# A change to a kernel

A Trainium2 kernel in raw Bass. Each change is traced through the code before it is run; then its result is given, and at the end why.

## The inputs

From the reference program:

~~~python
D_MODEL = 1024
BATCH = 1
SEQ = 256
DEPTH = 2
GRID_W = 64
CTX_LEN = 256
D_MIX = D_MODEL
HEAD_DIM = 64
CONV_CH = D_MIX // 4
CONV_K = 3
ATT_HEADS = D_MIX // 2 // HEAD_DIM
ATT_KV_HEADS = 2
ATT_GROUP = ATT_HEADS // ATT_KV_HEADS
WINDOW = 128
BLOCK = 128
GLA_HEADS = D_MIX // 4 // HEAD_DIM
GLA_DK = HEAD_DIM
GLA_DV = HEAD_DIM
GLA_RANK = 16
GLA_NORMALIZER = 16.0
GLA_CHUNK = 32
D_FF = ((8 * D_MODEL + 3 * 256 - 1) // (3 * 256)) * 256
N_MOD = 6
ROPE_BASE = 10000.0
EPS = 1e-6
COL_SIZES = (CONV_CH, CONV_CH, CONV_CH,
             ATT_HEADS * HEAD_DIM, ATT_KV_HEADS * HEAD_DIM, ATT_KV_HEADS * HEAD_DIM,
             GLA_HEADS * GLA_DK, GLA_HEADS * GLA_DK, GLA_HEADS * GLA_DV, GLA_HEADS * GLA_DV,
             2 * GLA_RANK)
N_IN = sum(COL_SIZES)
COL_SPLITS = tuple(int(v) for v in np.cumsum(COL_SIZES)[:-1])
N_MEM = 256
MLSTM_HEADS = 4
MLSTM_HEAD_DIM = D_MODEL // 16
MLSTM_WIDTH = MLSTM_HEADS * MLSTM_HEAD_DIM
MLSTM_CHUNK = 64
MLSTM_CONV = 4
def setup_inputs(seed=0):
    out = dict(first_inputs(seed))
    for name, value in second_inputs(seed + 1).items():
        if name != "x":
            out[name + "_2"] = value
    return out
def setup_inputs(seed=0):
    import zlib
    import numpy as np
    out = dict(_drawn_inputs(seed))
    spreads = {}
    factors = {'attn_sink': 3.886,
     'gla_norm_g': 3.989,
     'mlstm_b_i_2': 51.435,
     'conf_ln_b_2': 3.094,
     'norm_xattn_w_2': 3.54,
     'norm_final_w_2': 8.481,
     'mlstm_norm_w_2': 3.621}
    for name, (base, spread) in spreads.items():
        noise = np.random.default_rng([zlib.crc32(name.encode()), seed]).standard_normal(out[name].shape)
        drawn = base * np.exp(spread * noise) if base else spread * noise
        out[name] = __import__('jax').numpy.asarray(drawn.astype(out[name].dtype))
    for name, factor in factors.items():
        out[name] = (out[name] * factor).astype(out[name].dtype)
    return out
~~~

## The kernel

This version passes the check below. Parts that the changes do not touch are left out, as marked.

~~~python
from contextlib import ExitStack
import numpy as np
import concourse.bass as bass
from concourse import mybir
F32 = mybir.dt.float32
F32R = mybir.dt.float32r
U8 = mybir.dt.uint8
ALU = mybir.AluOpType
ACT = mybir.ActivationFunctionType
AX = mybir.AxisListType
P = 128
D = 1024
KT = D // P
T = 256
TT = T // P
EPS = 1e-6
DEPTH = 2
FF = 2816
FT = FF // P
HD = 64
N_EXP = 8
PIECE = 2048
SLOTS = 6
SPLITS = 3
AHEAD = 2
FFN_PIECES = FT + 2 * FT // 4
MOD_PIECES = 6 * D // 256
EARLY = 8
NEG = -1.0e30
# ... lines 30 to 32 left out
def vector_columns():
    at, n = {}, 0
    for layer in range(DEPTH):
        for name, width in B1_COLS.items():
            at[name, layer] = (n, n + width)
            n += width
    for layer in range(DEPTH):
# ... lines 40 to 57 stand in the diff
        def sb(name, shape, dt=F32, over=None):
            n = int(np.prod(shape[1:])) * (1 if dt == U8 else 4)
            at = place[over] if over else place["at"]
            if not over:
                place[name] = at
                place["at"] += -(-n // 32) * 32
            return nc.alloc_sbuf_tensor_at(name, shape, dt, offset=at)
        xT = sb("xT", [P, KT, 2 * T])
# ... lines 66 to 69 left out
        a_hi = sb("a_hi", [P, KT, 2 * T], F32R)
        Z = sb("Z", [P, FT * 2 * T])
        Zr = sb("Zr", [P, FT * 2 * T], F32R, over="Z")
        tok = sb("tok", [P, 4 * 384])
        ring = sb("ring", [P, SLOTS, PIECE])
        ring_lo = sb("ring_lo", [P, SLOTS, PIECE], F32R, over="ring")
        ring_hi = sb("ring_hi", [P, SPLITS, PIECE], F32R)
        cst = sb("cst", [P, N_CONST])
        vec = sb("vec", [P, N_VEC])
        lvl_mask = sb("lvl_mask", [P, 2 * LEVELS, P], U8)
# ... lines 80 to 87 stand in the diff
        psum = ctx.enter_context(nc.psum_tensor("psum", [P, 8, 512], F32))
        bank = [psum[:, i, :] for i in range(8)]
# ... lines 90 to 92 left out
        def const(name, lo=0, hi=None):
            a, b = CONST[name]
            return cst[:, a + lo:(b if hi is None else a + hi)]
        def v(name, layer=0, lo=0, hi=None):
            a, b = VEC[name, layer]
            return vec[:, a + lo:(b if hi is None else a + hi)]
        sems, seen = {}, {}
        def sem(name):
            if name not in sems:
                sems[name] = ctx.enter_context(nc.semaphore(name))
            return sems[name]
        def await_next(e, name, n=1):
            k = seen[e.engine, name] = seen.get((e.engine, name), 0) + n
            e.wait_ge(sem(name), k)
# ... lines 107 to 110 left out
        def link(e, ins):
            name = f"own_{str(e.engine).split('.')[-1]}"
            ins.then_inc(sem(name), 1)
            await_next(e, name)
        def phase_end(e):
            me = {nc.tensor.engine: "pe", nc.scalar.engine: "act", nc.vector.engine: "dve"}[e.engine]
            e.drain().then_inc(sem(f"phase_{me}"), 1)
            for other in ("pe", "act", "dve"):
# ... lines 119 to 145 stand in the diff
                ins.then_inc(sem(last_of), 1)
            elif stream["release"]:
                ins.then_inc(sem("piece_used"), 1)
                stream["release"] = False
            return ins
# ... lines 151 to 154 left out
        def pe_products(pe, groups, ready, who=None, between=lambda g: None):
            counts = {"act": base(pe, "product_out_act"), "dve": base(pe, "product_out_dve")}
            ends = []
            for g, (terms, rows_, n, _, held) in enumerate(groups):
# ... lines 159 to 163 left out
                for k, (stationary, moving) in enumerate(terms):
                    if g == 0:
                        await_next(pe, ready)
                    for i, (w, a) in enumerate(((hi, 0), (hi, 1), (lo, 0))):
                        last = k == len(terms) - 1 and i == 2
                        mm(pe, bank[g % 4][:, 0:n], stationary(w, a), moving(w, a), start=k == 0 and i == 0, stop=last,
                           last_of=f"product_in_{whose(g, who)}" if last else None)
# ... lines 171 to 174 left out
                ends.append((w, counts[w]))
# ... lines 176 to 185 stand in the diff
                await_next(e, f"product_in_{me}")
                for ev in evs:
                    if ev[0] == "copy":
                        _, out, scale, a, b = ev
# ... lines 190 to 220 left out
        def token_major(outs, first=0, lo=0, n=256, held="new"):
# ... lines 222 to 229 left out
        def pe_norm(pe, n0, n1):
            for k in range(KT):
# ... lines 232 to 240 stand in the diff
            act.activation(rs, rs, ACT.Exp, scale=-0.5).then_inc(sem("inverse_rms"), 1)
            for k in range(KT if split else 0):
                await_next(act, "normed")
                for a, b, gain, shift in segments:
                    if shift is not None:
                        ins = act.activation(hT[:, k, a:b], hT[:, k, a:b], ACT.Identity, bias=shift(k))
                if segments[0][3] is not None:
                    link(act, ins)
                act.activation(a_hi[:, k, n0:n1], hT[:, k, n0:n1], ACT.Copy).then_inc(sem("h_rounded"), 1)
        def dve_norm(dve, n0, n1, segments, split=True):
            def rest(k):
                await_next(dve, "h_rounded")
                dve.tensor_tensor(h_lo[:, k, n0:n1], hT[:, k, n0:n1], a_hi[:, k, n0:n1].bitcast(F32),
                                  ALU.subtract).then_inc(sem("h_split"), 1)
# ... lines 255 to 273 left out
                                  ALU.subtract).then_inc(sem("mix_split"), 1)
        THREE = ((0, 0), (0, 1), (1, 0))
        def hid(f, part, of=None):
# ... lines 277 to 323 left out
        def dve_ffn(dve, run, off, gains):
# ... lines 325 to 334 left out
            for j in range(FT // 2):
# ... lines 336 to 339 left out
                for q in range(4 * half, 4 * half + 4):
                    dve.wait_ge(sem("down"), run * 8 + q + 1)
                    ps, x = bank[4 + q % 4][:, 0:T], xT[:, q, off:off + T]
                    dve.scalar_tensor_tensor(x, ps, gains(q), x, ALU.mult, ALU.add).then_inc(sem("down_added"), 1)
# ... lines 344 to 350 stand in the diff
                if i < n:
                    u = units[i]
# ... lines 353 to 370 left out
                if i >= MIX:
# ... lines 372 to 375 left out
                    lo, hi = u["rows"]
                    for b, vt in enumerate(u["v"]):
# ... lines 378 to 386 stand in the diff
                if i < n:
                    u = units[i]
# ... lines 389 to 407 left out
                if i >= MIX:
                    u, j = units[i - MIX], i - MIX
                    act.wait_ge(sem("mixed"), mx + j + 1)
# ... lines 411 to 419 stand in the diff
                if i < n:
# ... lines 421 to 435 left out
                if i >= 1:
# ... lines 437 to 449 left out
                    elif u["sink"] is not None:
# ... lines 451 to 456 stand in the diff
            link(dve, dve.tensor_scalar(t, z, -1.0, None, ALU.mult))
# ... lines 458 to 462 left out
        def b1_groups(layer):
            n = 2 * T if layer == 0 else T
            zt = lambda i, b=n: Zt[:, i, 0:b]
            g = []
            for j, tiles in enumerate(((0, 1), (2, 3), (4, 5))):
                g += feature_major([zt(i) for i in tiles], 0, n)
            for tiles in ((6, 7), (8, 9)):
                g += feature_major([zt(i) for i in tiles], 0, n, HD ** -0.5)
            g += feature_major([zt(10, 2 * T)], 0, 2 * T)
            g += token_major([tok[:, t * 384:t * 384 + P] for t in range(4)], 0, P, P, "same")
            g += feature_major([zt(11), zt(12)], 0, n, HD ** -0.5)
            g += feature_major([zt(13, 2 * T), zt(14, 2 * T)], 0, 2 * T)
            g += token_major([tok[:, t * 384 + P:(t + 1) * 384] for t in range(4)])
            g += feature_major([zt(15), zt(16)], 0, n)
            g += feature_major([lrT(0), lrT(1)], 0, 2 * T, rows_=16)
            return g
# ... lines 479 to 560 stand in the diff
                     (lambda k, s=s: modT[:, layer, 24 * which + k, s:s + 1])) for s in range(n // T)]
            return segs
# ... lines 563 to 577 left out
                dve.tensor_tensor(t, bank[j % 4][:, 0:T], const("sin"), ALU.mult).then_inc(sem("rotated_read"), 1)
                link(dve, dve.tensor_tensor(z, z, const("cos"), ALU.mult))
# ... lines 580 to 594 left out
        def b1_units(layer):
            units = []
            for s in range(2 if layer == 0 else 1):
                for h in range(8):
                    g, t = divmod(h, 4)
                    r0 = g * HD
                    for q in range(TT):
                        tq = s * T + q * P
                        keys = (0, 2 * T) if s == 0 else (T, 2 * T)
                        nk = keys[1] - keys[0]
                        if s == 0:
                            mask = const("masks", 0, 512) if q == 1 else const("masks", 384, 896)
                        else:
                            mask = const("masks", 128, 384)
                        units.append(dict(apart=None,
                            scores=[(Zt[r0:r0 + HD, 6 + t, tq:tq + P], Zt[r0:r0 + HD, 10, keys[0]:keys[1]], nk)],
                            nk=nk, mask=mask, init=v("sink", layer, h, h + 1), sink=v("sink", layer, h, h + 1),
                            v=[tok[:, b * 384 + g * HD:b * 384 + (g + 1) * HD] for b in range(keys[0] // P, keys[1] // P)],
                            rows=((h % 2) * HD, (h % 2 + 1) * HD),
                            out=mixT[(h % 2) * HD:(h % 2 + 1) * HD, 2 + h // 2, tq:tq + P]))
            return units
# ... lines 616 to 761 left out
        def pe_gla_out(pe, layer):
# ... lines 763 to 765 left out
            for d in range(2):
                for i, t in enumerate(ORDER[d]):
# ... lines 768 to 774 left out
                    elif i > 0:
                        await_next(pe, "state")
                        pe.nop().then_inc(sem("state_used"), 1)
                    if i < 3:
# ... lines 779 to 783 left out
                        for c in range(2):
# ... lines 785 to 790 stand in the diff
                       tok[:, t * 384 + P + h * HD:t * 384 + P + (h + 1) * HD], gA[:, t, h, :],
                       start=False, stop=True, skip_group_check=True, last_of="gla_sum" if h == 3 else None)
            phase_end(pe)
        def act_gla_out(act, layer):
# ... lines 795 to 800 left out
            for d in range(2):
                for i, t in enumerate(ORDER[d][:3]):
# ... lines 803 to 807 left out
                                             bias=gB[d][:, c, edge:edge + 1])
# ... lines 809 to 814 stand in the diff
# ... lines 815 to 821 left out
            for d in range(2):
                for i, t in enumerate(ORDER[d][:3]):
# ... lines 824 to 829 left out
                    for c in range(2):
                        for r in range(2):
                            rr = slice(r * HD, (r + 1) * HD)
                            s = gS[rr, d, c, rr]
                            ins = dve.scalar_tensor_tensor(s, s, gD[rr, d, t, c:c + 1],
                                                           bank[5][rr, c * P + r * HD:c * P + (r + 1) * HD],
                                                           ALU.mult, ALU.add)
# ... lines 837 to 842 stand in the diff
            return n, Z[:, 0:2 * n].rearrange("p (c n) -> p c n", c=2)
# ... lines 844 to 877 left out
        def out_groups(kts, n, gains, per_piece):
            res = []
            for d in range(KT):
                c = d % per_piece
                w_ = per_piece * P
                terms = [((lambda w, _, k=k, c=c: w[:, k * w_ + c * P:k * w_ + (c + 1) * P]),
                          (lambda _, p, k=k: mix(p, k, 0, n))) for k in range(kts)]
                evs = [("resid", xT[:, d, s * T:(s + 1) * T], gains(d, s), s * T, (s + 1) * T) for s in range(n // T)]
                res.append((terms, P, n, evs, "new" if c == 0 else "same"))
            return res
# ... lines 888 to 1014 left out
                dve.tensor_scalar(B[:, j, 0:P], const("strict"), f[0], None, ALU.mult)
# ... lines 1016 to 1020 left out
                    dve.scalar_tensor_tensor(B[:, j, 0:P], const("ident"), i[0], B[:, j, 0:P], ALU.mult, ALU.add)
                    dve.scalar_tensor_tensor(B[:, j, 256:384], const("ident"), i[1], B[:, j, 256:384],
                                             ALU.mult, ALU.add)
# ... lines 1024 to 1204 left out
                dve.tensor_scalar(select[:, t, :], const("iota"), pos, None, ALU.is_equal)
                ins = dve.tensor_scalar(select_w[:, t, :], const("iota"), pos, GT[:, t, e],
                                        ALU.is_equal, ALU.mult)
# ... lines 1208 to 1281 left out
        def dve_expert(dve, pre, r, i, it, following):
            for j in range(PAIRS + 1):
# ... lines 1284 to 1292 left out
                if j >= 1:
                    dve.wait_ge(sem(pre + "_rounded"), r * PAIRS + j)
                    parts = Zr[:, (j - 1) * 4 * P:j * 4 * P].rearrange("p (c u n) -> p c u n", c=2, u=2)
                    dve.tensor_tensor(parts[:, :, 1, :], bank[2 + (j - 1) % 2][:, 0:T].rearrange("p (c n) -> p c n", c=2),
                                      parts[:, :, 0, :].bitcast(F32), ALU.subtract).then_inc(sem(pre + "_hidden"), 1)
                if j == 2:
                    dve_add_scattered(dve, pre, r)
            for j in range(PAIRS):
                split_ahead(dve, "dve", it=it)
                if j == 0:
                    dve_select(dve, pre, r + 1, following)
# ... lines 1304 to 1310 stand in the diff
                for i in range(2):
# ... lines 1312 to 1336 stand in the diff
                stream["release"] = False
# ... lines 1338 to 1340 left out
        def gate_gain(layer, which):
            return lambda d, s: modT[:, layer, 16 + 24 * which + d, s:s + 1]
# ... lines 1343 to 1359 stand in the diff
            for s in range(n_pieces % SLOTS):
                sp.wait_ge(sem("piece_used"), (rounds - 1) * SLOTS + s + 1)
                load(rounds * SLOTS + s, s)
            sp.wait_ge(sem("phase_dve"), EXPERT_PHASES)
            with sp.If(sp.value_load(overflow[0:1, 0:1], min_val=0, max_val=1) > 0):
                again = N_EXP * FFN_PIECES
                with sp.Fori(0, again // SLOTS, 1) as r:
                    for s in range(SLOTS):
                        sp.wait_ge(sem("piece_used"), n_pieces + r * SLOTS + s - SLOTS + 1)
                        load(r * SLOTS + (n_pieces + s - again), (n_pieces + s) % SLOTS)
            sp.nop()
            sp.wait_ge(sem("y_ready"), 1)
            sp.dma_start(y_out, hT[:, :, 0:T]).then_inc(sem("y_stored"), 16)
            sp.wait_ge(sem("y_stored"), 16)
        @block.tensor
        def _(pe):
# ... lines 1376 to 1398 stand in the diff
                if layer == 0:
# ... lines 1400 to 1406 left out
                pe_products(pe, b2_groups(layer), "h_split", B2_WHO)
# ... lines 1408 to 1414 left out
                pe_products(pe, out_groups(KT, T, one, 2), "mix_split", "dve")
                phase_end(pe)
                pe_norm(pe, 0, 2 * T)
                pe_products(pe, x_groups(layer), "h_split")
# ... lines 1419 to 1421 left out
                pe_products(pe, out_groups(4, T, one, 4), "mix_split", "dve")
# ... lines 1423 to 1428 left out
                    pe_products(pe, router_groups(), "h_split")
# ... lines 1430 to 1439 left out
        def _(act):
# ... lines 1441 to 1464 stand in the diff
                if layer == 0:
# ... lines 1466 to 1508 left out
        def _(dve):
# ... lines 1510 to 1534 stand in the diff
                if layer == 0:
# ... lines 1536 to 1583 left out
        def _(pool):
# ... lines 1585 to 1593 stand in the diff
    c["ident"] = np.eye(P)
    c["mean"] = np.full((P, P), 1.0 / D)
    c["head_mean"] = (r[:, None] // HD == r[None, :] // HD) / HD
    c["tri"] = r[:, None] <= r[None, :]
# ... lines 1598 to 1604 stand in the diff
        if m % 32 < 16:
# ... lines 1606 to 1610 left out
    after = np.where(r[None, :] >= r[:, None], 0.0, NEG)
    upto = np.where(r[None, :] <= r[:, None], 0.0, NEG)
# ... lines 1613 to 1630 left out
def by_columns(w, width=256):
    k, n = w.shape
    return w.reshape(k // P, P, n // width, width).transpose(2, 1, 0, 3).reshape(-1, P, PIECE)
def ffn_pieces(gate, up, down):
    g = gate.reshape(KT, P, FT, P).transpose(2, 1, 0, 3)
# ... lines 1636 to 1646 stand in the diff
def rows(x):
    x = np.asarray(x).reshape(1, -1)
    return np.broadcast_to(x, (P, x.shape[1]))
def kernel(**inputs):
    import concourse.bacc as bacc
# ... lines 1652 to 1667 stand in the diff
        w = i["w_in_2"][l]
# ... lines 1669 to 1679 left out
    vec = np.zeros((P, N_VEC), np.float32)
    def put(name, layer, cols):
        a, b = VEC[name, layer]
        vec[:, a:b] = cols
    for l in range(DEPTH):
# ... lines 1685 to 1700 left out
        put("norm_mem", l, columns(i["norm_mem_w_2"][l]))
# ... lines 1702 to 1708 stand in the diff
    consts, level_masks = constants()
    def turned(x):
# ... lines 1711 to 1717 stand in the diff
        A[name] = nc.dram_tensor(f"in_{name}", a.shape, mybir.dt.from_np(a.dtype), kind="ExternalInput").ap()
# ... lines 1719 to 1723 left out
~~~

## The check

Each version is built for the chip and then run in the instruction-level simulator with its race detector on. The run must end, and the outputs must be finite and agree with the reference within bounds. A version can fail by a data race, a semaphore race, a deadlock, NaN or inf, wrong values, a read of memory that it has not written, or a refusal by the build. The simulator fills memory that was never written with NaN and refuses most reads of bytes that still belong to an earlier tile. The race detector takes semaphore waits and drains, with what follows from them, as order. Queue order serves between TensorE's matmuls and transposes, except in the row-tile case below; on another engine it does not order a compute instruction's write after an earlier compute instruction's read, whatever the distance. It also counts as data races, when nothing orders them, two engines on one PSUM bank and 32-partition quadrant, reads included; two matmuls from different row tiles of one tiling mode into one bank and quadrant; and two Pool instructions in which different Q7 cores both read or both write the same 16 partitions, the cores being counted from each operand's start partition. A wait on an engine's compute instruction covers its earlier compute instructions. Most reads of SBUF or PSUM bytes last written under another tensor's name are refused, padding included.

## Change 1, to the kernel above

~~~diff
--- before.py
+++ after.py
@@ -40,18 +40,27 @@
         for name, width in B2_COLS.items():
             at[name, layer] = (n, n + width)
             n += width
-    for name, width in dict(final1=8, final2=8, c=16).items():
+    for name, width in dict(final1=8, final2=8).items():
         at[name, 0] = (n, n + width)
         n += width
     return at, n
 VEC, N_VEC = vector_columns()
 CONST = {}
 N_CONST = 0
-for _name, _w in (("ident", P), ("mean", P), ("head_mean", P), ("tri", P), ("tri_r", P), ("ones", P),
-                  ("strict", P), ("rot", P), ("pair", 2), ("iota", P), ("masks", 7 * P), ("cos", T), ("sin", T)):
+for _name, _w in (("mean", P), ("pair", 2), ("ident", P), ("head_mean", P), ("tri", P), ("tri_r", P), ("ones", P),
+                  ("strict", P), ("rot", P), ("iota", P), ("masks", 7 * P), ("cos", T), ("sin", T)):
     CONST[_name] = (N_CONST, N_CONST + _w)
     N_CONST += _w
 LEVELS = 7
+N_FIRST = CONST["pair"][1]
+MID = 2 * MOD_PIECES - 2 * EARLY
+FIRST_SPLITS = 11
+def stream_kinds():
+    return ["mod"] * EARLY + ["split"] * FIRST_SPLITS + ["mod"] * (MID + EARLY)
+def split_place(s):
+    kinds = stream_kinds()
+    at = [n for n, kind in enumerate(kinds) if kind == "split"]
+    return at[s] if s < len(at) else s - len(at) + len(kinds)
 def build(nc, A, y_out):
     with ExitStack() as ctx:
         place = {"at": -(-nc.sbuf_base // 32) * 32}
@@ -80,8 +89,9 @@
         gate_w = sb("gate_w", [17, DEPTH, 2, 256])
         modT = sb("modT", [P, DEPTH, 48, 2])
         a1 = sb("a1", [P, DEPTH, 2, KT, 2])
-        c_mat = sb("c_mat", [P, KT, 4], F32R)
-        mod_rows = sb("mod_rows", [4, 2, 256])
+        c_in = sb("c_in", [P, KT * 2])
+        c_mat = sb("c_mat", [P, KT, 32])
+        rows_a = sb("rows_a", [P, 16, 256], over="a_hi")
         sc = sb("sc", [P, 96])
         overflow = sb("overflow", [P, 1], mybir.dt.int32)
         assert place["at"] <= nc.sbuf_usable_end
@@ -119,27 +129,35 @@
                 if other != me:
                     await_next(e, f"phase_{other}")
         n_pieces = A["stream"].shape[0]
-        stream = {"n": 0, "release": False}
-        splits = {}
+        stream = {"n": 0, "s": 0, "release": False}
+        splits, wanted = {}, {}
         LOOP = 2 * FFN_PIECES
         def piece_slot(pe, it=0):
+            n, s = stream["n"], stream["s"]
+            stream["n"] += 1
+            stream["s"] += 1
+            pe.wait_ge(sem("piece_split"), s + 1 + it * LOOP)
+            return ring_hi[:, s % SPLITS, :], ring_lo[:, n % SLOTS, :]
+        def whole_slot(pe):
             n = stream["n"]
             stream["n"] += 1
-            pe.wait_ge(sem("piece_split"), n + 1 + it * LOOP)
-            return ring_hi[:, n % SPLITS, :], ring_lo[:, n % SLOTS, :]
-        def split_ahead(e, who, more=1, it=0):
-            more += 0 if who in splits else AHEAD
-            for n in range(splits.get(who, 0), splits.get(who, 0) + more):
-                raw, hi, lo = ring[:, n % SLOTS, :], ring_hi[:, n % SPLITS, :], ring_lo[:, n % SLOTS, :]
+            pe.wait_ge(sem(f"piece_in_{n % SLOTS}"), 16 * (n // SLOTS + 1))
+            return ring[:, n % SLOTS, :]
+        def split_ahead(e, who, more=1, it=0, upto=None):
+            wanted[who] = wanted.get(who, AHEAD) + more
+            end = wanted[who] if upto is None else min(wanted[who], upto)
+            for s in range(splits.get(who, 0), end):
+                n = split_place(s)
+                raw, hi, lo = ring[:, n % SLOTS, :], ring_hi[:, s % SPLITS, :], ring_lo[:, n % SLOTS, :]
                 if who == "act":
                     e.wait_ge(sem(f"piece_in_{n % SLOTS}"), 16 * (n // SLOTS + 1) + it * (16 * LOOP // SLOTS))
-                    if n >= SPLITS:
-                        e.wait_ge(sem("piece_used"), n - SPLITS + 1 + it * LOOP)
+                    if s >= SPLITS:
+                        e.wait_ge(sem("piece_used"), split_place(s - SPLITS) + 1 + it * LOOP)
                     e.activation(hi, raw, ACT.Copy).then_inc(sem("piece_rounded"), 1)
                 else:
-                    e.wait_ge(sem("piece_rounded"), n + 1 + it * LOOP)
+                    e.wait_ge(sem("piece_rounded"), s + 1 + it * LOOP)
                     e.tensor_tensor(lo, raw, hi.bitcast(F32), ALU.subtract).then_inc(sem("piece_split"), 1)
-            splits[who] = splits.get(who, 0) + more
+            splits[who] = end
         def mm(pe, *args, last_of=None, **kw):
             ins = pe.matmul(*args, **kw)
             if last_of:
@@ -176,10 +194,10 @@
                 between(g)
             for w, k in counts.items():
                 seen[pe.engine, f"product_out_{w}"] = k
-        def take_products(e, me, groups, who=None, between=lambda g: None):
+        def take_products(e, me, groups, who=None, between=lambda g: None, upto=None):
             for g, (_, rows_, n, evs, held) in enumerate(groups):
                 if held == "new":
-                    split_ahead(e, me)
+                    split_ahead(e, me, upto=upto)
                 if whose(g, who) != me:
                     between(g)
                     continue
@@ -232,9 +250,12 @@
                 await_next(pe, "squared")
                 mm(pe, bank[0][:, n0:n1], const("mean"), hT[:, k, n0:n1], start=k == 0, stop=k == KT - 1,
                    last_of="mean_square" if k == KT - 1 else None)
-        def act_norm(act, n0, n1, segments, split=True):
+        def act_squares(act, n0, n1):
             for k in range(KT):
                 act.activation(hT[:, k, n0:n1], xT[:, k, n0:n1], ACT.Square).then_inc(sem("squared"), 1)
+        def act_norm(act, n0, n1, segments, split=True, squares=True):
+            if squares:
+                act_squares(act, n0, n1)
             await_next(act, "mean_square")
             rs = mixT[:, 0, n0:n1]
             link(act, act.activation(rs, bank[0][:, n0:n1], ACT.Ln, bias=EPS))
@@ -344,7 +365,7 @@
         BUF, TURN, MIX = 4, 2, 3
         S = [hT[:, i, 0:512] for i in range(BUF)]
         PT = [hT[:, BUF + i, 0:512] for i in range(2)]
-        def pe_attention(pe, units):
+        def pe_attention(pe, units, between=lambda i: None):
             n = len(units)
             s_rd, p_rdy, pt_cp, o_cp = (base(pe, x) for x in ("scores_read", "probs", "probs_turned", "heads_out"))
             for i in range(n + MIX):
@@ -378,9 +399,10 @@
                         last = b == len(u["v"]) - 1
                         mm(pe, bank[4 + j % 2][lo:hi, 0:P], vt, PT[j % 2][:, b * P:(b + 1) * P],
                            start=b == 0, stop=last, last_of="mixed" if last else None)
+                between(i)
             for x in ("scores_read", "probs", "probs_turned", "heads_out"):
                 advance(pe, x, n)
-        def act_attention(act, units):
+        def act_attention(act, units, between=lambda i: None):
             n = len(units)
             nm, td, mx = (base(act, x) for x in ("neg_max", "turned", "mixed"))
             for i in range(n + MIX):
@@ -411,9 +433,10 @@
                     lo, hi = u["rows"]
                     act.activation(u["out"], bank[4 + j % 2][lo:hi, 0:P], ACT.Copy)\
                        .then_inc(sem("heads_out"), 1)
+                between(i)
             for x in ("neg_max", "turned", "mixed"):
                 advance(act, x, n)
-        def dve_attention(dve, units):
+        def dve_attention(dve, units, between=lambda i: None):
             n = len(units)
             so, ex, td = (base(dve, x) for x in ("scores", "exps", "turned"))
             for i in range(n + 1):
@@ -451,6 +474,8 @@
                         link(dve, dve.tensor_tensor(den, den, sc[:, col + 3:col + 4], ALU.add))
                     link(dve, dve.reciprocal(sc[:, col + 5:col + 6], den))
                     dve.tensor_scalar(Sj, Sj, sc[:, col + 5:col + 6], None, ALU.mult).then_inc(sem("probs"), 1)
+                between(i)
+            between(n + 1)
             for x in ("scores", "exps", "turned"):
                 advance(dve, x, n)
         def dve_log_sigmoid_a(dve, z, t):
@@ -479,82 +504,81 @@
         lr_ones = Zt[0:32, 17:19, :]
         def lrT(d):
             return Zt[0:16, 17 + d, :]
-        class Mod:
-            def __init__(self, e, me, first, n):
-                self.e, self.me, self.first, self.n, self.k = e, me, first, n, 0
-            def step(self):
-                k, self.k = self.k, self.k + 1
-                if self.me == "pe" and k <= self.n:
-                    pe_mod_step(self.e, self.first, self.n, k)
-                elif self.me != "pe" and k < self.n:
-                    split_ahead(self.e, self.me)
-                    if self.me == "act":
-                        act_mod_rows(self.e, self.first + k)
-            def among(self, groups, steps=1):
-                def between(g):
-                    if g + 1 == len(groups) or groups[g + 1][4] == "new":
-                        for _ in range(steps):
-                            self.step()
-                return between
-            def finish(self):
-                while self.k <= self.n:
-                    self.step()
-                if self.me == "dve":
-                    dve_mod_take(self.e, self.first, self.n)
-        def pe_mod_step(pe, first, n, k):
-            m = first + k
-            if k >= 1:
-                pe.wait_ge(sem("mod_rows"), m)
+        def pe_mod_piece(pe, m):
+            w = whole_slot(pe)
+            if m >= 2:
+                pe.wait_ge(sem("mod_rows"), m - 1)
+            for k in range(KT):
+                q = slice(k % 4 * 32, k % 4 * 32 + 32)
+                mm(pe, bank[6 + m % 2][q, 0:256], c_mat[:, k, :], w[:, k * 256:(k + 1) * 256], start=k < 4, stop=k >= 4,
+                   last_of="mod_sums" if k == KT - 1 else None)
+            stream["release"] = True
+        def act_mod_rows(act, m, first, rows_at):
+            act.wait_ge(sem("mod_sums"), m + 1)
+            act.activation(rows_at[:, m - first, :], bank[6 + m % 2][:, 0:256], ACT.Copy).then_inc(sem("mod_rows"), 1)
+        def pe_mod_columns(pe, first, n, rows_at):
+            pe.wait_ge(sem("mod_rows"), first + n)
+            for m in range(first, first + n):
                 for j in range(2):
-                    mm(pe, bank[7][:, 4 * (k - 1) + 2 * j:4 * (k - 1) + 2 * j + 2],
-                       mod_rows[:, (m - 1) % 2, j * P:(j + 1) * P],
-                       cst[0:4, CONST["pair"][0]:CONST["pair"][1]], start=True, stop=True,
-                       last_of="mod_columns" if j == 1 else None)
-            if k < n:
-                w = piece_slot(pe)
-                for kt in range(KT):
-                    for part in range(2):
-                        last = kt == KT - 1 and part == 1
-                        mm(pe, bank[6][0:4, 0:256], c_mat[:, kt, :], w[part][:, kt * 256:(kt + 1) * 256],
-                           start=kt == 0 and part == 0, stop=last, last_of="mod_sums" if last else None)
-                stream["release"] = True
-        def act_mod_rows(act, m):
-            act.wait_ge(sem("mod_sums"), m + 1)
-            if m >= 2:
-                act.wait_ge(sem("mod_columns"), m - 1)
-            act.activation(mod_rows[:, m % 2, :], bank[6][0:4, 0:256], ACT.Copy).then_inc(sem("mod_rows"), 1)
+                    mm(pe, bank[7][:, 4 * m + 2 * j:4 * m + 2 * j + 2], rows_at[:, m - first, j * P:(j + 1) * P],
+                       const("pair"), start=True, stop=True,
+                       last_of="mod_columns" if m == first + n - 1 and j == 1 else None)
         def dve_mod_take(dve, first, n):
+            await_next(dve, "mod_columns")
             layer, p = divmod(first, MOD_PIECES)
-            dve.wait_ge(sem("mod_columns"), first + n)
             link(dve, dve.tensor_tensor(modT[:, layer, 2 * p:2 * (p + n), :],
-                                        bank[7][:, 0:4 * n].rearrange("p (j s) -> p j s", s=2),
+                                        bank[7][:, 4 * first:4 * (first + n)].rearrange("p (j s) -> p j s", s=2),
                                         v("b_mod", layer, 2 * p, 2 * (p + n)).unsqueeze(2).to_broadcast([P, 2 * n, 2]),
                                         ALU.add))
             for i, name in ((0, "norm1"), (1, "norm2")):
                 lo = 8 + 24 * i
                 if 2 * p <= lo < 2 * (p + n):
-                    dve.scalar_tensor_tensor(a1[:, layer, i, :, :], modT[:, layer, lo:lo + 8, :], 1.0,
-                                             v(name, layer).unsqueeze(2).to_broadcast([P, KT, 2]),
-                                             ALU.add, ALU.mult)
-        def pe_mod(pe):
-            await_next(pe, "c_split")
-            Mod(pe, "pe", 0, EARLY).finish()
-            phase_end(pe)
-        def act_mod(act):
-            act.wait_ge(sem("vectors_in"), 16 * N_LOADS)
-            link(act, act.activation(v("c"), v("c"), ACT.Silu))
-            c = v("c").rearrange("p (k s) -> p k s", s=2)
-            act.activation(c_mat[:, :, 0:2], c, ACT.Copy).then_inc(sem("c_rounded"), 1)
-            Mod(act, "act", 0, EARLY).finish()
-            phase_end(act)
-        def dve_mod(dve):
-            dve.wait_ge(sem("vectors_in"), 16 * N_LOADS)
-            dve.tensor_copy(lvl_mask[:, :, :].rearrange("p l n -> p (l n)"), Z[:, 0:2 * LEVELS * P])
-            await_next(dve, "c_rounded")
-            dve.tensor_tensor(c_mat[:, :, 2:4], v("c").rearrange("p (k s) -> p k s", s=2),
-                              c_mat[:, :, 0:2].bitcast(F32), ALU.subtract).then_inc(sem("c_split"), 1)
-            Mod(dve, "dve", 0, EARLY).finish()
-            phase_end(dve)
+                    ins = dve.scalar_tensor_tensor(a1[:, layer, i, :, :], modT[:, layer, lo:lo + 8, :], 1.0,
+                                                   v(name, layer).unsqueeze(2).to_broadcast([P, KT, 2]),
+                                                   ALU.add, ALU.mult)
+                    link(dve, ins)
+        MID_BATCHES = ((EARLY, MOD_PIECES - EARLY), (MOD_PIECES, MID - (MOD_PIECES - EARLY)))
+        LAST_MOD = 2 * MOD_PIECES - EARLY
+        def pe_first(pe):
+            pe.wait_ge(sem("c_cleared"), 1)
+            await_next(pe, "c_ready")
+            pe.wait_ge(sem("consts_in"), 16)
+            for m in range(4):
+                pe_mod_piece(pe, m)
+            pe_norm(pe, 0, 2 * T)
+            for m in range(4, EARLY):
+                pe_mod_piece(pe, m)
+            pe_mod_columns(pe, 0, EARLY, rows_a)
+        def act_first(act):
+            act.wait_ge(sem("c_in"), 16)
+            act.wait_ge(sem("c_cleared"), 1)
+            act.activation(c_mat[:, :, 0:2], c_in[:, :].rearrange("p (k s) -> p k s", s=2), ACT.Silu)\
+               .then_inc(sem("c_ready"), 1)
+            act_mod_rows(act, 0, 0, rows_a)
+            act_mod_rows(act, 1, 0, rows_a)
+            act.wait_ge(sem("x_in"), 32)
+            act_squares(act, 0, 2 * T)
+            for m in range(2, EARLY):
+                act_mod_rows(act, m, 0, rows_a)
+        def dve_first(dve):
+            dve.memset(c_mat[:, :, :], 0.0).then_inc(sem("c_cleared"), 1)
+            dve.wait_ge(sem("vectors_in"), 16)
+            dve_mod_take(dve, 0, EARLY)
+            dve.wait_ge(sem("x_in"), 32)
+        def pe_mod_mid(pe, i):
+            if i < MID:
+                pe_mod_piece(pe, EARLY + i)
+            for first, n in MID_BATCHES:
+                if i + EARLY == first + n:
+                    pe_mod_columns(pe, first, n, rows_a)
+        def act_mod_mid(act, i):
+            for first, n in MID_BATCHES:
+                if first <= i - 1 + EARLY < first + n:
+                    act_mod_rows(act, i - 1 + EARLY, first, rows_a)
+        def dve_mod_mid(dve, i):
+            for first, n in MID_BATCHES:
+                if i + EARLY == first + n + 1:
+                    dve_mod_take(dve, first, n)
         def b1_segments(layer, which, n):
             segs = [(s * T, (s + 1) * T,
                      (lambda k, s=s: a1[:, layer, which, k, s:s + 1]),
@@ -785,6 +809,10 @@
                             mm(pe, bank[5][:, c * P:(c + 1) * P], gKt[:, c * P:(c + 1) * P],
                                tok[:, t * 384 + P + c * P:t * 384 + P + (c + 1) * P], start=True, stop=True,
                                last_of="state_step" if c == 1 else None)
+                    if layer == 0:
+                        pe_mod_piece(pe, LAST_MOD + 4 * d + i)
+            if layer == 0:
+                pe_mod_columns(pe, LAST_MOD, EARLY, rows_a)
             for t in outs:
                 for h in range(4):
                     mm(pe, bank[t][(h % 2) * HD:(h % 2 + 1) * HD, (h // 2) * P:(h // 2 + 1) * P],
@@ -809,6 +837,11 @@
                     ins.then_inc(sem("key_exp"), 1)
                     await_next(act, "keys_turned")
                     act.activation(gKt, bank[4][:, 0:256], ACT.Copy).then_inc(sem("keys_copied"), 1)
+                    if layer == 0:
+                        act_mod_rows(act, LAST_MOD + 3 * d + i, LAST_MOD, rows_a)
+            if layer == 0:
+                for m in (6, 7):
+                    act_mod_rows(act, LAST_MOD + m, LAST_MOD, rows_a)
             advance(act, "keys_decayed", 1)
             phase_end(act)
         def dve_gla_out(dve, layer):
@@ -837,6 +870,8 @@
                     link(dve, ins)
                     dve.nop().then_inc(sem("state"), 1)
                 await_next(dve, "state_used")
+            if layer == 0:
+                dve_mod_take(dve, LAST_MOD, EARLY)
             phase_end(dve)
         def gla_o(layer):
             n = 2 * T if layer == 0 else T
@@ -1304,7 +1339,7 @@
                 if j == PAIRS // 2 + 1:
                     dve_gather(dve, pre, r + 1)
         def pe_experts(pe, pre, first):
-            n0 = stream["n"]
+            n0, s0 = stream["n"], stream["s"]
             pe_gather(pe, pre, 0)
             release_now(pe)
             with pe.Fori(0, N_EXP // 2, 1) as e:
@@ -1312,25 +1347,25 @@
                     pe_expert(pe, pre, e * 2 + i, i, e + first)
                 release_now(pe)
             pe_scatter(pe, pre, N_EXP, 0)
-            stream["n"] = n0
+            stream["n"], stream["s"] = n0, s0
         def act_experts(act, pre, first):
-            n0 = splits["act"]
+            n0, w0 = splits["act"], wanted["act"]
             for _ in range(2):
                 act.nop().then_inc(sem(pre + "_y_copied"), 1)
             act_gather(act, pre, 0, 0)
             with act.Fori(0, N_EXP // 2, 1) as e:
                 for i in range(2):
                     act_expert(act, pre, e * 2 + i, i, e + first)
-            splits["act"] = n0
+            splits["act"], wanted["act"] = n0, w0
         def dve_experts(dve, pre, first):
-            n0 = splits["dve"]
+            n0, w0 = splits["dve"], wanted["dve"]
             dve_select(dve, pre, 0, slice(0, 1))
             dve_gather(dve, pre, 0)
             with dve.Fori(0, N_EXP // 2, 1) as e:
                 for i in range(2):
                     dve_expert(dve, pre, e * 2 + i, i, e + first, bass.ds(e * 2 + i + 1, 1))
             dve_add_scattered(dve, pre, N_EXP)
-            splits["dve"] = n0
+            splits["dve"], wanted["dve"] = n0, w0
         def release_now(pe):
             if stream["release"]:
                 pe.drain().then_inc(sem("piece_used"), 1)
@@ -1343,17 +1378,26 @@
         block = ctx.enter_context(nc.Block())
         @block.sync
         def _(sp):
-            for name, dst in (("xT", xT[:, :, 0:T]), ("ctxT", xT[:, :, T:2 * T]), ("vectors", vec[:, :]),
-                              ("constants", cst[:, :]), ("level_masks", Z[:, 0:2 * LEVELS * P]),
-                              ("gate_w", gate_w[:, :, :, :])):
-                sp.dma_start(dst, A[name]).then_inc(sem("vectors_in"), 16)
+            sp.dma_start(c_in[:, :], A["c"]).then_inc(sem("c_in"), 16)
+            sp.dma_start(cst[:, 0:N_FIRST], A["constants"][:, 0:N_FIRST]).then_inc(sem("consts_in"), 16)
             def load(n, s):
                 src = A["stream"][n] if isinstance(n, int) else A["stream"][bass.ds(n, 1)].rearrange("o p c -> (o p) c")
                 sp.dma_start(ring[:, s, :], src).then_inc(sem(f"piece_in_{s}"), 16)
-            for s in range(SLOTS):
-                load(s, s)
+            for n in range(2 * SLOTS):
+                if n == 2:
+                    sp.dma_start(xT[:, :, 0:T], A["xT"]).then_inc(sem("x_in"), 16)
+                    sp.dma_start(xT[:, :, T:2 * T], A["ctxT"]).then_inc(sem("x_in"), 16)
+                if n == 4:
+                    sp.dma_start(vec[:, :], A["vectors"]).then_inc(sem("vectors_in"), 16)
+                if n >= SLOTS:
+                    sp.wait_ge(sem("piece_used"), n - SLOTS + 1)
+                load(n, n % SLOTS)
+                if n == EARLY:
+                    sp.dma_start(cst[:, N_FIRST:N_CONST], A["constants"][:, N_FIRST:N_CONST]).then_inc(sem("rest_in"), 16)
+                    sp.dma_start(Z[:, 0:2 * LEVELS * P], A["level_masks"]).then_inc(sem("rest_in"), 16)
+                    sp.dma_start(gate_w[:, :, :, :], A["gate_w"]).then_inc(sem("rest_in"), 16)
             rounds = n_pieces // SLOTS
-            with sp.Fori(1, rounds, 1) as r:
+            with sp.Fori(2, rounds, 1) as r:
                 for s in range(SLOTS):
                     sp.wait_ge(sem("piece_used"), (r - 1) * SLOTS + s + 1)
                     load(r * SLOTS + s, s)
@@ -1376,23 +1420,19 @@
             for layer in range(DEPTH):
                 n = 2 * T if layer == 0 else T
                 if layer == 0:
-                    pe_mod(pe)
-                pe_norm(pe, 0, 2 * T)
-                groups, mod = b1_groups(layer), Mod(pe, "pe", layer * MOD_PIECES + EARLY, MOD_PIECES - EARLY)
-                pe_products(pe, groups, "h_split", None, mod.among(groups))
-                mod.finish()
+                    pe_first(pe)
+                else:
+                    pe_norm(pe, 0, 2 * T)
+                pe_products(pe, b1_groups(layer), "h_split")
                 phase_end(pe)
                 pe_rope(pe, layer)
-                pe_attention(pe, b1_units(layer))
+                pe_attention(pe, b1_units(layer), (lambda i: pe_mod_mid(pe, i)) if layer == 0 else lambda i: None)
                 phase_end(pe)
                 pe_gla_gates(pe, layer)
                 pe_gla_levels(pe, layer)
                 pe_gla_out(pe, layer)
                 pe_gla_norm(pe, layer)
-                groups, mod = out_groups(KT, n, gate_gain(layer, 0), 2), Mod(pe, "pe", MOD_PIECES, EARLY)
-                pe_products(pe, groups, "mix_split", "dve", mod.among(groups, 2) if layer == 0 else lambda g: None)
-                if layer == 0:
-                    mod.finish()
+                pe_products(pe, out_groups(KT, n, gate_gain(layer, 0), 2), "mix_split", "dve")
                 phase_end(pe)
                 pe_norm(pe, 0, n)
                 pe_ffn(pe, 2 * layer, first=True)
@@ -1441,24 +1481,19 @@
             for layer in range(DEPTH):
                 n = 2 * T if layer == 0 else T
                 if layer == 0:
-                    act_mod(act)
-                act_norm(act, 0, 2 * T, b1_segments(layer, 0, 2 * T))
-                groups, mod = b1_groups(layer), Mod(act, "act", layer * MOD_PIECES + EARLY, MOD_PIECES - EARLY)
-                take_products(act, "act", groups, None, mod.among(groups))
-                mod.finish()
+                    act_first(act)
+                act_norm(act, 0, 2 * T, b1_segments(layer, 0, 2 * T), squares=layer > 0)
+                take_products(act, "act", b1_groups(layer), upto=FIRST_SPLITS if layer == 0 else None)
                 phase_end(act)
                 act_rope(act, layer)
-                act_attention(act, b1_units(layer))
+                act_attention(act, b1_units(layer), (lambda i: act_mod_mid(act, i)) if layer == 0 else lambda i: None)
                 phase_end(act)
                 act_gla_gates(act, layer)
                 act_gla_levels(act, layer)
                 act_gla_out(act, layer)
                 act_gla_norm(act, layer)
                 act_split_mix(act, KT, n)
-                groups, mod = out_groups(KT, n, gate_gain(layer, 0), 2), Mod(act, "act", MOD_PIECES, EARLY)
-                take_products(act, "act", groups, "dve", mod.among(groups, 2) if layer == 0 else lambda g: None)
-                if layer == 0:
-                    mod.finish()
+                take_products(act, "act", out_groups(KT, n, gate_gain(layer, 0), 2), "dve")
                 phase_end(act)
                 act_norm(act, 0, n, b1_segments(layer, 1, n))
                 act_ffn(act, 2 * layer)
@@ -1510,25 +1545,23 @@
             for layer in range(DEPTH):
                 n = 2 * T if layer == 0 else T
                 if layer == 0:
-                    dve_mod(dve)
+                    dve_first(dve)
                 dve_norm(dve, 0, 2 * T, b1_segments(layer, 0, 2 * T))
-                dve.memset(lr_ones, 1.0)
-                groups, mod = b1_groups(layer), Mod(dve, "dve", layer * MOD_PIECES + EARLY, MOD_PIECES - EARLY)
-                take_products(dve, "dve", groups, None, mod.among(groups))
-                mod.finish()
+                if layer == 0:
+                    dve.wait_ge(sem("rest_in"), 48)
+                    link(dve, dve.tensor_copy(lvl_mask[:, :, :].rearrange("p l n -> p (l n)"), Z[:, 0:2 * LEVELS * P]))
+                dve.memset(lr_ones, 1.0).then_inc(sem("masks_taken"), 1)
+                take_products(dve, "dve", b1_groups(layer), upto=FIRST_SPLITS if layer == 0 else None)
                 phase_end(dve)
                 dve_rope_conv(dve, layer)
-                dve_attention(dve, b1_units(layer))
+                dve_attention(dve, b1_units(layer), (lambda i: dve_mod_mid(dve, i)) if layer == 0 else lambda i: None)
                 phase_end(dve)
                 dve_gla_gates(dve, layer)
                 dve_gla_levels(dve, layer)
                 dve_gla_out(dve, layer)
                 dve_gla_norm(dve, layer)
                 dve_split_mix(dve, KT, n)
-                groups, mod = out_groups(KT, n, gate_gain(layer, 0), 2), Mod(dve, "dve", MOD_PIECES, EARLY)
-                take_products(dve, "dve", groups, "dve", mod.among(groups, 2) if layer == 0 else lambda g: None)
-                if layer == 0:
-                    mod.finish()
+                take_products(dve, "dve", out_groups(KT, n, gate_gain(layer, 0), 2), "dve")
                 phase_end(dve)
                 dve_norm(dve, 0, n, b1_segments(layer, 1, n))
                 dve_ffn(dve, 2 * layer, 0, lambda q: gate_gain(layer, 1)(q, 0))
@@ -1585,9 +1618,8 @@
             for other in ("pe", "act", "dve"):
                 pool.wait_ge(sem(f"phase_{other}"), B1_PHASES)
             pool.dma_start(xT[:, :, T:2 * T], A["memT"]).then_inc(sem("mem_in"), 16)
-N_LOADS = 6
-EXPERT_PHASES = 42
-B1_PHASES = 19
+EXPERT_PHASES = 41
+B1_PHASES = 18
 def constants():
     r = np.arange(P)
     c = {}
@@ -1598,7 +1630,7 @@
     c["tri_r"] = r[:, None] >= r[None, :]
     c["ones"] = np.ones((P, P))
     c["strict"] = r[:, None] > r[None, :]
-    c["pair"] = (r[:, None] % 2 == np.arange(2)[None, :]) & (r[:, None] < 4)
+    c["pair"] = r[:, None] % 32 == np.arange(2)[None, :]
     c["iota"] = np.tile(r, (P, 1))
     rot = np.zeros((P, P))
     for m in range(P):
@@ -1636,11 +1668,6 @@
     u = up.reshape(KT, P, FT, P).transpose(2, 1, 0, 3)
     d = down.reshape(FT, P, 2, 512).transpose(2, 0, 1, 3).reshape(2 * FT // 4, 4, P, 512).transpose(0, 2, 1, 3)
     return [np.concatenate([g, u], 3).reshape(FT, P, PIECE), d.reshape(-1, P, PIECE)]
-def among(main, other, steps):
-    res = []
-    for k in range(len(main)):
-        res += [main[k:k + 1], other[k * steps:(k + 1) * steps]]
-    return np.concatenate(res + [other[len(main) * steps:]], 0)
 def columns(x, tile=P):
     x = np.asarray(x)
     return x.reshape(-1, P).T
@@ -1652,16 +1679,16 @@
     from concourse.bass_utils import run_bass_kernel_spmd
     i = {k: np.asarray(a) for k, a in inputs.items()}
     pieces = []
-    early_mod = [by_columns(i["w_mod"][1])[0:EARLY], np.zeros((0, P, PIECE), np.float32)]
+    mods = np.concatenate([by_columns(i["w_mod"][l]) for l in range(DEPTH)], 0)
     heads = np.array([64 * h + k for t in range(4) for h in (t, t + 4) for k in range(64)])
     for l in range(DEPTH):
         w = i["w_in"][l]
         none = np.zeros((D, 112), np.float32)
         w = np.concatenate([w[:, 0:768], w[:, 768:1280][:, heads], w[:, 1280:2576], none, w[:, 2576:2592], none], 1)
-        mod = by_columns(i["w_mod"][l])
         if l == 0:
-            pieces.append(mod[0:EARLY])
-        pieces += [among(by_columns(w), mod[EARLY:], 1), among(by_columns(i["w_out"][l]), early_mod[l], 2)]
+            pieces += [mods[0:EARLY], by_columns(w), mods[EARLY:], by_columns(i["w_out"][l])]
+        else:
+            pieces += [by_columns(w), by_columns(i["w_out"][l])]
         for _ in range(2 if l == 0 else 1):
             pieces += ffn_pieces(i["w_up"][l][:, 0:FF], i["w_up"][l][:, FF:2 * FF], i["w_down"][l])
     for l in range(DEPTH):
@@ -1702,7 +1729,7 @@
         put("norm_ffn", l, columns(i["norm_ffn_w_2"][l]))
     put("final1", 0, columns(i["final_norm_g"]))
     put("final2", 0, columns(i["norm_final_w_2"]))
-    put("c", 0, np.stack([columns(i["c"][0]), columns(i["c_ctx"])], 2).reshape(P, 16))
+    c_both = np.stack([columns(i["c"][0]), columns(i["c_ctx"])], 2).reshape(P, 16)
     gate_w = np.zeros((17, DEPTH, 2, 256), np.float32)
     gate_w[0:16] = i["gla_gate_w"].transpose(2, 0, 1, 3)
     gate_w[16] = i["gla_gate_b"]
@@ -1711,7 +1738,7 @@
         return np.ascontiguousarray(x.T.reshape(KT, P, T).transpose(1, 0, 2))
     arrays = dict(
         stream=np.concatenate(pieces, 0), xT=turned(i["x"][0]), ctxT=turned(i["ctx"][0]), memT=turned(i["mem_2"][0]),
-        vectors=vec, constants=consts, level_masks=level_masks, gate_w=gate_w)
+        c=c_both, vectors=vec, constants=consts, level_masks=level_masks, gate_w=gate_w)
     nc = bacc.Bacc("TRN2", target_bir_lowering=False, num_devices=1)
     A = {}
     for name, a in arrays.items():
~~~

### Trace

1. Hunks in order.
- Constants: `mean`, `pair` move first (N_FIRST = 130); `c` leaves `vec`. MOD_PIECES = 24, EARLY = 8, MID = 32, FIRST_SPLITS = 11.
- Buffers: `c_in`; `c_mat` F32 [P,8,32]; `rows_a` [P,16,256] over `a_hi`.
- Stream: whole pieces read from `ring`, split pieces counted by `s`; `split_ahead` gains `upto`.
- `act_squares` is separated from `act_norm`.
- Attention: `between(i)` hooks on PE, ACT and DVE.
- Modulation: pieces in banks 6/7, rows in `rows_a`, columns in bank 7, semaphores `mod_sums`, `mod_rows`, `mod_columns`.
- GLA: eight pieces with a final take. Experts: saved counters. Loads: new order and semaphores. Main bodies: mod phase removed. Host: piece order, `pair`, `c`.

2. Does the stream order match the kinds? The widened `w_in` is 768+512+1296+112+16+112 = 2816 columns, so 11 pieces. Host: `mods[0:EARLY]` (8), 11, `mods[EARLY:]` (40). `stream_kinds` gives 8+11+(32+8). `split_place(11)` = 59, the first `w_out` piece. The sequences agree.

3. First modulation. DVE clears `c_mat`; ACT waits `c_cleared`, then writes columns 0:2 and increments `c_ready`; PE waits for both. Each piece's eight matmuls go to quadrants `k % 4`, starting for k<4 and adding for k>=4. All start at row group 0, so these are column tiles of one bank. Rows 2..31 of each quadrant are zero products, and `pair` (r%32 == 0 or 1) sums four quadrants. `rows_a` is fully written over 128 partitions before the columns read it.

4. Can the first section stall? Piece 3 waits `mod_rows` 2; ACT does rows 0 and 1 before the squares, so PE reaches `pe_norm`. Piece 4 waits 3, and ACT does row 2 after the squares. Load 6 needs `piece_used` 1, released by piece 1's first matmul, which has no `last_of`. `rest_in` loads follow load 8, which needs `piece_used` 3. Nothing waits in a circle.

5. Does the level-mask copy race with ACT's product copies into `Z`? The copy now comes after `dve_norm`, so `h_split` does not cover it. PE's first group, however, also waits `piece_split` >= 1 in `piece_slot`, and DVE's first subtraction is inside `take_products`, after the linked copy and the `lr_ones` memset. ACT waits on PE's product. That chain also carries `rest_in`, so `ident` and the other late constants are covered.

6. Is `a_hi` written over `rows_a` too early? `dve_mod_take(0, EARLY)` awaits `mod_columns`, whose increment is on PE's last column matmul; `dve_norm` follows on DVE and ACT's `a_hi` write waits `normed`. The reads are complete by then.

7. Splits. `wanted` starts at AHEAD = 2 and adds one per new group; `upto` clips at 11. ACT for s>=3 waits `piece_used` at `split_place(s-3)+1`, e.g. s=3 waits 9, released after piece 8 is used. s=11 waits for position 16's release. These thresholds follow stream positions properly.

8. Attention, layer 0: units = 2*8*2 = 32. `MID_BATCHES` = (8,16) and (24,16). PE at step i issues piece 8+i into bank `6 + m % 2`; ACT at step i reads row 7+i. Piece m waits only `mod_rows` >= m-1, i.e. row m-2 copied, so two banks alternate safely against ACT.
 - Step i=0: piece 8, bank 6. Step 1: piece 9, bank 7, and ACT takes row 8.

9. Batch boundary. At PE i=16: piece 24 into bank 6, then `i + EARLY == 24`, so `pe_mod_columns(8,16)` waits `mod_rows` 24 (ACT row 23 at its step 16) and writes bank 7 columns 32:96. DVE's take condition is `i + EARLY == first + n + 1`, so 25, i=17: it awaits `mod_columns` and reads `bank[7][:, 32:96]`.
 At PE i=17: `pe_mod_piece(25)` writes `bank[6 + 25 % 2]` = bank 7, all four quadrants, columns 0:256. That covers the 32:96 that DVE is to read.

10. Does anything hold piece 25 until DVE's take is done? Its own waits are `piece_in` of slot 25%6 = 1 and `mod_rows` >= 24. The latter was already met for the columns and comes from ACT.
 Could an attention wait do it? Lines 353 to 370 are left out. The take runs after DVE's step 17, which needs the scores of unit 17 that PE issues in its own step 17. Covering the take would need a semaphore after it. The take's `link` increments `own_...`, awaited by DVE itself. The next attention increment from DVE is in its step 18, which handles unit 18's scores or unit 17's probs. PE in step 17 turns unit 15 (TURN = 2) and mixes unit 14 (MIX = 3), so it does not need those; waiting for DVE's handling of unit 18's scores before issuing them would be a cycle. ACT's row 23 was copied at ACT step 16, so its `mod_rows` increment cannot carry the DVE take either. The order is missing.

11. PE therefore can write bank 7 while DVE reads it in the same quadrants, or overwrite the modulation columns before the read. The Trainium skill's PSUM page says any TensorE write against a VectorE read in one bank and quadrant collides, with no arbitration.

12. `rows_a` slot 0 at that boundary: ACT row 24 at step 17 follows PE's column reads if ACT step 17 waits on unit 17's scores through `neg_max`; that line is left out. PE issues those scores after the columns, which makes this plausible, and the verdict does not need it.

13. Second batch: columns at i=32, where `i < MID` is false, so no piece follows; DVE takes at `between(n + 1)`, i=33. `phase_end` separates it from GLA pieces. The early batch likewise has phases before piece 9. GLA: piece 43 waits `mod_rows` 42, rows 40 and 41, done at d=0 i=0,1; piece 47 waits 46, row 45, at d=1 i=2. No stall; the final take comes after all pieces.

14. Phase constants drop by one for the removed `pe_mod` phase, 42 to 41 and 19 to 18, consistently.

15. Weighing: the only fault found is PE piece 25 into bank 7 against `dve_mod_take(8, 16)`, unordered on every schedule. Overwritten modulation would also give wrong values, but the race detector should meet the unordered pair first. The forecast is a data race in layer 0's attention.

Verdict before the run: it fails with a data race (chance of passing: 5 in 100).

### Result

The version failed with a data race.

~~~text
PsumBankConflict: PSUM bank conflict (core 0): DVE READ(psum) and the earlier PE WRITE(psum) both use PSUM bank 7, partitions 0-31, and nothing orders them: the earlier instruction is PE instruction #1056 and engine DVE is only synchronized with PE instructions through #1043.
Prior Instruction I-1512 :  PE Matmult out=[dt.float32@psum_set+3584:[[4096, 32], [1, 256]]] in=[dt.float32@ring_58_set+1024:[[12288, 128], [1, 256]], dt.float32@c_mat_68_set+128:[[256, 128], [1, 32]]] start_tensor_calc=False stop_tensor_calc=True tile_size=(128, 32) tile_position=(0, 0) 
Current Instruction I-22461 : DVE TensorTensor wait:S[mod_columns]>=2 out=[dt.float32@modT_65_set+32:[[192, 128], [1, 64]]] in=[dt.float32@psum_set+3616:[[4096, 128], [1, 64]], dt.float32@vec_62_set+16:[[450, 128], [1, 32], [0, 2]]] op=AluOpType.add  update:S[own_DVE]++1
~~~

## Trying a fix

Steps 9 and 10 found this fault. PE #1056 is piece 25's k=4 matmul (`c_mat` +128, `ring` +1024: stream position 36, slot 0). DVE reads bank 7 columns 32:96, `psum` +3616, ordered only through PE #1043. PE needs a count raised after the take.

~~~diff
--- before.py
+++ after.py
@@ -531,4 +531,5 @@
                                         v("b_mod", layer, 2 * p, 2 * (p + n)).unsqueeze(2).to_broadcast([P, 2 * n, 2]),
                                         ALU.add))
+            dve.nop().then_inc(sem("mod_taken"), 1)
             for i, name in ((0, "norm1"), (1, "norm2")):
                 lo = 8 + 24 * i
@@ -567,4 +568,6 @@
             dve.wait_ge(sem("x_in"), 32)
         def pe_mod_mid(pe, i):
+            if i + EARLY == MOD_PIECES + 1:
+                pe.wait_ge(sem("mod_taken"), 2)
             if i < MID:
                 pe_mod_piece(pe, EARLY + i)
~~~

The linked bank 7 read precedes the `nop`, as with `state`. The early take counts 1 and this one 2, so piece 25 waits for the right read. PE has issued the scores of unit 17 by then, and DVE needs nothing later, so no cycle is likely. Later takes have no piece behind them before `phase_end`. The remaining risk is a fault hidden so far in the GLA section, such as bank 6 or 7 or `a_hi` being in use in left-out lines. Chance of passing: 77 in 100.

The patched version passed the check.

The run confirms that PE's wait for `mod_taken` 2 closes the reported pair and that nothing else stops the check; the patched version was not run on a chip. It cures the fault with one edge. PE gives up running piece 25, and its attention work behind it, beside the take. The forecast that no cycle is likely leaned on left-out attention waits; the run bears it out.

## Why change 1 failed

The Trainium skill's PSUM page decides the case: a TensorE write and a VectorE read in one bank and quadrant need a semaphore between them, whichever columns they touch. Before the change, DVE's take ended `finish()` and `phase_end` followed on PE, ACT and DVE, so no later modulation matmul could reach the bank early. The change put pieces and takes inside one attention phase, where `mod_rows` reports ACT's copies and the count that piece 25 waits for says nothing of DVE's take.

A chip can be harmed: the same page gives `PSUM_COLLISION` and wrong data for the overlap, and a piece written first destroys the columns.

The trace in hindsight. Steps 9 and 10 decided it. Step 10 has one false number: "`piece_in` of slot 25%6 = 1". `whole_slot` counts stream positions, and 11 split pieces lie before this one, so piece 25 is at position 36, slot 0, as the first try found. Step 10's account of scores and turned units, the increment behind step 6's `normed` wait and step 12 lean on left-out lines; the message settles only step 10's missing order. Step 12's doubt about `rows_a` was not settled by the failing run; the patched version passed with those lines unchanged.

To carry over. When a change gives a PSUM bank a second use while another engine still has results to take from it, check that the next write to that bank in the same quadrants is ordered, directly or through other waits, after the reads of every engine that takes from it, whichever columns they use.
